# Start-up of the first norm: DMA load order, product staged in a PSUM bank, and rearranged Vector and Scalar preambles

A Trainium2 kernel in raw Bass, reviewed for correctness before it was run.

## The reference

~~~python
import jax, jax.numpy as jnp
from jax import lax
import numpy as np
D_MODEL = 1024
BATCH = 1
SEQ = 512
DEPTH = 2
MIX_WIDTH = D_MODEL
CONV_WIDTH = MIX_WIDTH // 2
CONV_GROUPS = 8
CONV_K = 3
RET_HEADS = 4
RET_WIDTH = MIX_WIDTH - CONV_WIDTH
RET_HEAD_DIM = RET_WIDTH // RET_HEADS
CHUNK = 128
D_FF = 4 * D_MODEL
ROPE_BASE = 10000.0
EPS = 1e-6
N_MOD = 6
IN_SIZES = (CONV_WIDTH, CONV_WIDTH, CONV_WIDTH, RET_WIDTH, RET_WIDTH, RET_WIDTH, RET_WIDTH)
IN_COLS = sum(IN_SIZES)
IN_SPLITS = [int(s) for s in np.cumsum(IN_SIZES)[:-1]]
kernel_name = "hybrid_shortconv_retention_adaln_trunk"
def rms_norm(x, g):
    xf = x.astype(jnp.float32)
    y = xf * lax.rsqrt(jnp.mean(xf * xf, axis=-1, keepdims=True) + EPS)
    return (y * g.astype(jnp.float32)).astype(x.dtype)
def rope_tables(t, d):
    inv_freq = ROPE_BASE ** (-jnp.arange(0, d, 2, dtype=jnp.float32) / d)
    ang = jnp.arange(t, dtype=jnp.float32)[:, None] * inv_freq[None, :]
    return jnp.cos(ang), jnp.sin(ang)
def apply_rope(u, cos, sin):
    half = u.shape[-1] // 2
    u1, u2 = u[..., :half], u[..., half:]
    cs, sn = cos[None, :, None, :], sin[None, :, None, :]
    return jnp.concatenate([u1 * cs - u2 * sn, u1 * sn + u2 * cs], axis=-1)
def short_conv(u, w):
    return lax.conv_general_dilated(
        u, w[:, None, :].astype(u.dtype), window_strides=(1,),
        padding=[(CONV_K - 1, 0)], dimension_numbers=('NWC', 'WIO', 'NWC'),
        feature_group_count=u.shape[-1])
def retention_chunkwise(q, k, v):
    b, t, h, d = q.shape
    n = t // CHUNK
    log_g = jnp.log1p(-jnp.exp2(-5.0 - jnp.arange(h, dtype=jnp.float32)))
    idx = jnp.arange(CHUNK, dtype=jnp.float32)
    diff = idx[:, None] - idx[None, :]
    causal = diff >= 0
    inner_decay = jnp.where(causal[None],
                            jnp.exp(log_g[:, None, None] * jnp.where(causal, diff, 0.0)[None]),
                            0.0)
    xi = jnp.exp(log_g[:, None] * (idx + 1.0)[None])
    zeta = jnp.exp(log_g[:, None] * (CHUNK - 1.0 - idx)[None])
    chunk_decay = jnp.exp(log_g * CHUNK)
    qc = q.reshape(b, n, CHUNK, h, d)
    kc = k.reshape(b, n, CHUNK, h, d)
    vc = v.reshape(b, n, CHUNK, h, d)
    scores = jnp.einsum('bnihd,bnjhd->bnhij', qc, kc) * inner_decay[None, None]
    inner = jnp.einsum('bnhij,bnjhe->bnihe', scores, vc)
    kv = jnp.einsum('bnjhd,bnjhe,hj->nbhde', kc, vc, zeta)
    def step(state, kv_n):
        return state * chunk_decay[None, :, None, None] + kv_n, state
    _, states = lax.scan(step, jnp.zeros((b, h, d, d), jnp.float32), kv)
    cross = jnp.einsum('bnihd,nbhde,hi->bnihe', qc, states, xi)
    return (inner + cross).reshape(b, t, h, d)
def setup_inputs(seed: int = 0) -> dict:
    key = jax.random.key(seed)
    ks = jax.random.split(key, 14)
    f32 = jnp.float32
    x = jax.random.normal(ks[0], (BATCH, SEQ, D_MODEL), f32)
    c = jax.random.normal(ks[1], (BATCH, D_MODEL), f32)
    norm1_g = 1.0 + 0.05 * jax.random.normal(ks[2], (DEPTH, D_MODEL), f32)
    w_in = jax.random.normal(ks[3], (DEPTH, D_MODEL, IN_COLS), f32) * D_MODEL ** -0.5
    conv_w = jax.random.normal(ks[4], (DEPTH, CONV_K, CONV_WIDTH), f32) * CONV_K ** -0.5
    ret_norm_g = 1.0 + 0.05 * jax.random.normal(ks[5], (DEPTH, RET_WIDTH), f32)
    w_out = jax.random.normal(ks[6], (DEPTH, MIX_WIDTH, D_MODEL), f32) * MIX_WIDTH ** -0.5
    norm2_g = 1.0 + 0.05 * jax.random.normal(ks[7], (DEPTH, D_MODEL), f32)
    w_up = jax.random.normal(ks[8], (DEPTH, D_MODEL, D_FF), f32) * D_MODEL ** -0.5
    w_down = jax.random.normal(ks[9], (DEPTH, D_FF, D_MODEL), f32) * D_FF ** -0.5
    w_ada = jax.random.normal(ks[10], (DEPTH, D_MODEL, N_MOD * D_MODEL), f32) * (0.5 * D_MODEL ** -0.5)
    b_ada = 0.02 * jax.random.normal(ks[11], (DEPTH, N_MOD * D_MODEL), f32)
    final_g = 1.0 + 0.05 * jax.random.normal(ks[12], (D_MODEL,), f32)
    return {"x": x, "c": c, "norm1_g": norm1_g, "w_in": w_in, "conv_w": conv_w,
            "ret_norm_g": ret_norm_g, "w_out": w_out, "norm2_g": norm2_g,
            "w_up": w_up, "w_down": w_down, "w_ada": w_ada, "b_ada": b_ada,
            "final_g": final_g}
def reference(x, c, norm1_g, w_in, conv_w, ret_norm_g, w_out, norm2_g,
              w_up, w_down, w_ada, b_ada, final_g):
    b, t, _ = x.shape
    cos, sin = rope_tables(t, RET_HEAD_DIM)
    c_act = jax.nn.silu(c)
    for l in range(DEPTH):
        mod = (c_act @ w_ada[l] + b_ada[l])[:, None, :]
        sh1, sc1, g1, sh2, sc2, g2 = jnp.split(mod, N_MOD, axis=-1)
        h = rms_norm(x, norm1_g[l]) * (1.0 + sc1) + sh1
        proj = h @ w_in[l]
        cb, cc, cu, q, k, v, gr = jnp.split(proj, IN_SPLITS, axis=-1)
        y_conv = cb * short_conv(cc * cu, conv_w[l])
        qh = apply_rope(q.astype(jnp.float32).reshape(b, t, RET_HEADS, RET_HEAD_DIM), cos, sin)
        kh = apply_rope(k.astype(jnp.float32).reshape(b, t, RET_HEADS, RET_HEAD_DIM), cos, sin)
        kh = kh * (RET_HEAD_DIM ** -0.5)
        vh = v.astype(jnp.float32).reshape(b, t, RET_HEADS, RET_HEAD_DIM)
        o = retention_chunkwise(qh, kh, vh)
        mu = jnp.mean(o, axis=-1, keepdims=True)
        var = jnp.mean(jnp.square(o - mu), axis=-1, keepdims=True)
        o = ((o - mu) * lax.rsqrt(var + EPS)).reshape(b, t, RET_WIDTH)
        o = (o * ret_norm_g[l].astype(jnp.float32)).astype(x.dtype)
        y_ret = jax.nn.silu(gr) * o
        mix = jnp.concatenate([y_conv, y_ret], axis=-1) @ w_out[l]
        x = x + g1 * mix
        h2 = rms_norm(x, norm2_g[l]) * (1.0 + sc2) + sh2
        x = x + g2 * (jnp.square(jax.nn.relu(h2 @ w_up[l])) @ w_down[l])
    return rms_norm(x, final_g)
_drawn_inputs = setup_inputs
def setup_inputs(seed=0):
    import zlib
    import numpy as np
    out = dict(_drawn_inputs(seed))
    spreads = {}
    factors = {'ret_norm_g': 5.365}
    for name, (base, spread) in spreads.items():
        noise = np.random.default_rng([zlib.crc32(name.encode()), seed]).standard_normal(out[name].shape)
        drawn = base * np.exp(spread * noise) if base else spread * noise
        out[name] = __import__('jax').numpy.asarray(drawn.astype(out[name].dtype))
    for name, factor in factors.items():
        out[name] = (out[name] * factor).astype(out[name].dtype)
    return out
~~~

## The kernel before

This version passed the check below.

Parts that the change does not touch are left out, as marked.

~~~python
from contextlib import ExitStack
import concourse.bass as bass
from concourse import mybir
P = 128
D = 1024
T = 512
DEPTH = 2
KT = D // P
HEADS = 4
EPS = 1e-6
SLOTS = 4
UNITS = 100
STEPS = UNITS // SLOTS
MODS = 6 * KT
TOKEN_TILES = T // P
HALVES = (slice(0, T // 2), slice(T // 2, T))
WHOLE = slice(0, T)
HALVES_D = (slice(0, D // 2), slice(D // 2, D))
SQ_MIX, SQ_MLP = 4 + 2 * 4, 6 + 2 * 2
SQ = SQ_MIX + SQ_MLP
FIRST_MODS = 2 * KT
HALF_TILES = 16
U_V, U_QK, U_HEAD, U_OUT = 0, 4, 12, 28
U_UP = (36, 68)
U_DOWN = (52, 84)
EA_QK, EA_HEAD, EA_UP = 0, 8, (16, 32)
EA = 48
ED_HEAD, ED_OUT, ED_DOWN = 0, 8, (20, 28)
ED = 38
XS_H, XS_Y, XS_H2, XS_U = 0, 16, 24, (40, 56)
XS = 72
C_G1, C_G2, C_CONV, C_RET = 0, 8, 16, 28
PARAMS = 32
M_GATE1, M_SH2, M_SC2, M_GATE2 = range(2 * KT, MODS, KT)
F32 = mybir.dt.float32
F32R = mybir.dt.float32r
ALU = mybir.AluOpType
ACT = mybir.ActivationFunctionType
AX_X = mybir.AxisListType.X
def trunk(nc, xT, c_cols, weights, ada, params, bias, final_g, identity, tables, outT):
    with ExitStack() as ctx:
        def sb(name, shape, dt=F32):
            return ctx.enter_context(nc.sbuf_tensor(name, shape, dt))
        def sem(name):
            return ctx.enter_context(nc.semaphore(name))
        arena_at = -(-nc.sbuf_base // 32) * 32
        arena = sb("arena", [P, 16, D])
        over = [arena_at]
        def view(name, shape, dt=F32):
            size = 4
# ... lines 51 to 97 left out
        sc_sum = sb("sc_sum", [P, KT])
        sc_bias = sb("sc_bias", [P, KT])
        warm = sb("warm", [P, 1])
        gm = sb("gm", [P, 2, KT])
        eps = sb("eps", [P, 1])
        vsum = sb("vsum", [P, HEADS])
        ones = sb("ones", [P, P])
        mean_d = sb("mean_d", [P, 1])
        mean_e = sb("mean_e", [P, P], F32R)
        buf_a = sb("buf_a", [P, 2, T])
        buf_b = sb("buf_b", [P, 2, T])
        ring = [buf_a[:, 0, :], buf_a[:, 1, :], buf_b[:, 0, :], buf_b[:, 1, :]]
        ssum = sb("ssum", [P, T])
        std = sb("std", [P, TOKEN_TILES])
        rstd = sb("rstd", [P, TOKEN_TILES])
        z = sb("z", [P, T + 2])
        ps = ctx.enter_context(nc.psum_tensor("ps", [P, 8, T], F32))
        S_BANK = (4, 5, 6, 6)
        S_COL = (0, 0, 0, 256)
        S_AT = (0, 512, 896, 1152)
        STAT, RMS, O = 4, 5, 7
        OUT_BANK = ((6, 7, 0, 1), (2, 3, 6, 7))
        QK_BANK = (6, 7, 2, 3)
        DOWN_BANK = ((2, 3), (6, 7))
        rinv = ps[:, RMS, :]
        c_row = ps[:, 6:8, :].rearrange("p a t -> p (a t)")
        squared = [ps[:, i, :] for i in range(4)]
        c_in, par_in, rope_in, decay_in = sem("c_in"), sem("par_in"), sem("rope_in"), sem("decay_in")
        x_in = [sem(f"x_in{i}") for i in range(2)]
        sh_in = [sem(f"sh_in{i}") for i in range(KT)]
        sc_in = [sem(f"sc_in{i}") for i in range(KT)]
        w_in = [sem(f"w_in{i}") for i in range(SLOTS)]
        ada_in = [sem(f"ada_in{i}") for i in range(SLOTS)]
        consts = sem("consts")
        c_exp, c_step, c_ps, c_ready = sem("c_exp"), sem("c_step"), sem("c_ps"), sem("c_ready")
        w_hi_done = sem("w_hi_done")
        w_lo_done = sem("w_lo_done")
        pe_half = sem("pe_half")
        pe_unit = sem("pe_unit")
        ada_done = sem("ada_done")
        x_squared, x_added = sem("x_squared"), sem("x_added")
        sh_product, sh_summed, sh_ready = sem("sh_product"), sem("sh_summed"), sem("sh_ready")
        sc_summed = sem("sc_summed")
        mod_added = sem("mod_added")
        evac_act = sem("evac_act")
        evac_dve = sem("evac_dve")
        xs_hi, xs_lo = sem("xs_hi"), sem("xs_lo")
        sq_ready = sem("sq_ready")
        ssum_added = sem("ssum_added")
        ssum_clear = sem("ssum_clear")
        stat_ps, norm_std, norm_r, rinv_ps = sem("stat_ps"), sem("norm_std"), sem("norm_r"), sem("rinv_ps")
        gm_ready = sem("gm_ready")
        xr_ready = sem("xr_ready")
        rope_step = sem("rope_step")
        rope_done = sem("rope_done")
# ... lines 153 to 162 left out
        out_ready, out_done = sem("out_ready"), sem("out_done")
        block = ctx.enter_context(nc.Block())
        def below(value, limit, size=1):
            return nc.s_assert_within(value, 0, limit - size,
                                      skip_runtime_bounds_check_because="under If(l < DEPTH - 1) or If(h < HEADS - 1)")
        @block.sync
        def _(sp):
            def load_weight(l, step, j):
                u = l * UNITS + step * SLOTS + (SLOTS + j)
                sp.wait_ge(w_lo_done, u + 1)
                sp.dma_start(w_raw[:, j, :], weights[bass.ds(below(u, DEPTH * UNITS), 1), :, :].rearrange("a p n -> p (a n)")
                             ).then_inc(w_in[j], 16)
            def load_ada(b, slot, since):
                sp.wait_ge(ada_done, b + (SLOTS - since + 1))
                sp.dma_start(ada_raw[:, slot, :],
                             ada[bass.ds(below(b + FIRST_MODS, DEPTH * MODS), 1), :, :].rearrange("a p n -> p (a n)")
                             ).then_inc(ada_in[slot], 16)
            def load_step(l, step, adas, b, since=SLOTS):
                for j in range(SLOTS):
                    load_weight(l, step, j)
                    for a in range(j * adas // SLOTS, (j + 1) * adas // SLOTS):
                        load_ada(b + a, a % since, since)
            sp.dma_start(c_col[:, 0, :], c_cols).then_inc(c_in, 16)
            sp.dma_start(ident[:], identity).then_inc(c_in, 16)
            for i in range(2):
                sp.dma_start(x[:, 4 * i:4 * i + 4, :], xT[4 * i:4 * i + 4, :, :].rearrange("k p t -> p k t")
                             ).then_inc(x_in[i], 16)
            for j in range(SLOTS):
                sp.dma_start(w_raw[:, j, :], weights[j, :, :]).then_inc(w_in[j], 16)
            sp.dma_start(par[:], params).then_inc(par_in, 16)
            sp.dma_start(bia[:], bias).then_inc(par_in, 16)
            sp.dma_start(fin_g[:], final_g).then_inc(par_in, 16)
            for i in range(KT):
                sp.dma_start(arena[:, 2 * i, :], ada[2 * i, :, :]).then_inc(sh_in[i], 16)
                sp.dma_start(arena[:, 2 * i + 1, :], ada[2 * i + 1, :, :]).then_inc(sc_in[i], 16)
            sp.wait_ge(w_lo_done, 2 * SLOTS)
            with sp.Fori(0, DEPTH) as l:
                b0 = l * MODS
                for j in range(SLOTS):
                    load_weight(l, 0, j)
                with sp.If(l < 1):
                    at = slice(HEADS * T, HEADS * T + 2 * T)
                    sp.dma_start(tab[:, at], tables[:, at]).then_inc(rope_in, 16)
                for j in range(SLOTS):
                    load_ada(b0 + j, j, SLOTS)
                with sp.If(l < 1):
                    at = slice(0, HEADS * T)
                    sp.dma_start(tab[:, at], tables[:, at]).then_inc(decay_in, 16)
                load_step(l, 1, 4, b0 + 4)
                load_step(l, 2, 4, b0 + 8)
                with sp.Fori(0, HEADS) as i:
                    load_step(l, i + 3, 2, b0 + i * 2 + 12, since=2)
                for j in range(SLOTS):
                    load_weight(l, 7, j)
                    load_ada(b0 + (20 + j), j, 2 if j < 2 else SLOTS)
                load_step(l, 8, 0, 0)
                with sp.Fori(0, 4) as i:
                    load_step(l, i + 9, 2, b0 + i * 2 + 24, since=2)
                with sp.Fori(0, 8) as i:
                    load_weight(l, i + 13, 0)
                    load_weight(l, i + 13, 1)
                    with sp.If(l < DEPTH - 1):
# ... lines 225 to 232 left out
            for half, at in enumerate(HALVES):
                for k in range(0, KT, 2):
                    sp.wait_ge(out_ready, half * KT + k + 2)
                    sp.dma_start(outT[k:k + 2, :, at].rearrange("k p t -> p k t"), x[:, k:k + 2, at]
                                 ).then_inc(out_done, 16)
            sp.wait_ge(out_done, 16 * KT)
        @block.tensor
        def _(pe):
# ... lines 241 to 246 left out
            def unit(u, j, bank, hi, lo, k0=0, first=True, last=True):
                pe.wait_ge(w_lo_done, u + (SLOTS + 1))
                for k in range(KT):
                    mm = three(bank, j, k, hi[:, k0 + k, :], lo[:, k0 + k, :], first and k == 0, last and k == KT - 1)
                mm.then_inc(pe_unit, 1)
            def unit_half(j, bank, half, hi, lo, k0=0, first=True, last=True):
                for k in range(KT):
                    mm = three(bank, j, k, hi[:, k0 + k, :], lo[:, k0 + k, :], first and k == 0, last and k == KT - 1,
                               HALVES[half])
                if half:
                    mm.then_inc(pe_unit, 1)
                elif last:
                    mm.then_inc(pe_half, 1)
            def mean_squares(n, half, added, tiles=2):
                pe.wait_ge(ssum_added, added + 2)
                for t in range(half * 2, half * 2 + tiles):
                    mm = nc.tensor.matmul(ps[:, STAT, t:t + 1], ssum[:, t * P:(t + 1) * P], mean_d[:],
                                          start=True, stop=True, skip_group_check=True)
                mm.then_inc(stat_ps, 1)
            def spread(n, half, at):
                pe.wait_ge(norm_r, n * 4 + half * 2)
                nc.tensor.matmul(ps[:, RMS, at], ones[:], ssum[:, at], start=True, stop=True).then_inc(rinv_ps, 1)
            def v_tile(k, t, units, start, last):
                a, b = units
# ... lines 271 to 275 left out
                return nc.tensor.matmul(out, hl, wh, start=False, stop=last, skip_group_check=True)
            def v_end(k0, tiles, xs=None):
                for units in ((0, 2), (2, 4)):
                    for k in range(k0, KT):
                        if xs is not None and units[0] == 0:
                            pe.wait_ge(xs_lo, xs + (k + 1))
                        for t in tiles:
                            mm = v_tile(k, t, units, False, k == KT - 1)
                            if k == KT - 1 and t < 3 and units[0]:
                                mm.then_inc(v_ready, 1)
                    mm.then_inc(pe_unit, 2)
            def v_step(u, xs, n, added):
                for units in ((0, 2), (2, 4)):
                    for j in range(*units):
                        pe.wait_ge(w_lo_done, u + (j + SLOTS + 1))
                    for part in ([0, 1],) if units[0] == 0 else ([0], [1]):
                        for k in range(KT):
                            if units[0] == 0:
                                pe.wait_ge(xs_lo, xs + (k + 1))
                            for t in part:
                                mm = v_tile(k, t, units, units[0] == 0 and k == 0, k == KT - 1)
                        if units[0]:
                            mm.then_inc(v_ready, 1)
                        if part == [0, 1]:
                            mean_squares(n, 1, added)
# ... lines 301 to 303 left out
                for k in range(4):
                    pe.wait_ge(xs_lo, xs + (KT + k + 1))
                    for t in (2, 3):
                        v_tile(k, t, (0, SLOTS), k == 0, False)
                v_end(4, (2, 3), xs + KT)
            def first_step(u, xs, n, added):
                def product(half, j, k):
                    return three(j, j, k, h_hi[:, k, :], h_lo[:, k, :], half == 0 and k == 0, k == KT - 1, HALVES[half])
                for j in range(2):
                    pe.wait_ge(w_lo_done, u + (j + SLOTS + 1))
                    for k in range(4):
                        if j == 0:
                            pe.wait_ge(xs_lo, xs + (k + 1))
                        product(0, j, k)
                for k in range(4, KT):
# ... lines 319 to 358 left out
            with pe.Fori(0, DEPTH) as l:
# ... lines 360 to 366 left out
                with pe.Fori(0, HEADS) as h:
# ... lines 368 to 397 left out
                    nc.tensor.matmul(ps[:, STAT, :], mean_e[:], osq_hi[:], start=True, stop=False)
                    nc.tensor.matmul(ps[:, STAT, :], mean_e[:], osq_lo[:], start=False, stop=True).then_inc(var_ps, 1)
                    pe.wait_ge(evac_dve, ed + h * 2 + 2)
                    unit(uh + 3, 3, 3, h_hi, h_lo)
                for k0, k1 in ((0, 6), (6, KT)):
                    for j in range(SLOTS):
                        if k0 == 0:
                            pe.wait_ge(w_lo_done, u0 + (U_OUT + j + SLOTS + 1))
                        for k in range(k0, k1):
                            if j == 0:
                                pe.wait_ge(xs_lo, xs + (XS_Y + k + 1))
                            mm = three(j, j, k, y_hi[:, k, :], y_lo[:, k, :], k == 0, k == KT - 1)
                        if k0:
                            mm.then_inc(pe_unit, 1)
                n, added = l * 2 + 1, l * SQ
                for half in range(2):
                    for j in range(SLOTS):
                        if half == 0:
                            pe.wait_ge(w_lo_done, u0 + (U_OUT + SLOTS + j + SLOTS + 1))
                        if half or j >= 2:
                            pe.wait_ge(evac_dve, ed + (2 + ED_OUT + (j + 3 if half else j - 1)))
                        unit_half(j, OUT_BANK[half][j], half, y_hi, y_lo)
                        if half and j == 0:
# ... lines 421 to 423 left out
                for half in range(2):
# ... lines 425 to 432 left out
                    with pe.Fori(0, 4 - half) as i:
                        for m in range(2):
                            pe.wait_ge(evac_act, ea + (EA_UP[half] + 15 + m))
                            pe.wait_ge(evac_dve, ed + i * 2 + (ED_DOWN[half] + m + 1))
                            for kk in range(2):
                                pe.wait_ge(xs_lo, xs + (XS_U[half] + 8 * (kk + 1)))
                                unit(u0 + i * SLOTS + (U_DOWN[half] + 2 * m + kk), 2 * m + kk, 2 + m, u_hi, u_lo,
                                     k0=8 * kk, first=(kk == 0), last=(kk == 1))
# ... lines 441 to 460 left out
        def _(act):
            def split_hi(l, step, j):
                u = l * UNITS + step * SLOTS + (SLOTS + j)
                act.wait_ge(w_in[j], (l * STEPS + step) * 16 + 32)
                act.wait_ge(pe_unit, u + 1)
                nc.scalar.copy(w_hi[:, j, :], w_raw[:, j, :]).then_inc(w_hi_done, 1)
            def pe_has(l, u):
                act.wait_ge(pe_unit, l * UNITS + u + (SLOTS + 1))
# ... lines 469 to 473 left out
            def norm_root(n, half, tiles=2):
                act.wait_ge(stat_ps, n * 2 + half)
                t = slice(half * 2, half * 2 + 2) if tiles == 2 else slice(0, tiles)
                nc.scalar.activation(std[:, t], ps[:, STAT, t], ACT.Sqrt, bias=eps[:, 0:1]).then_inc(norm_std, 1)
            def high(n, which, half, k):
                shift = 2 * k if which == 0 else M_SH2 + k
                act.wait_ge(xr_ready, n * 16 + (half * KT + k - 7))
                nc.scalar.activation(h_hi[:, k, HALVES[half]], ring[k % 4][:, HALVES[half]], ACT.Identity,
                                     bias=mod[:, shift:shift + 1]).then_inc(xs_hi, 1)
            def square(added, s, xk, at=WHOLE):
                act.wait_ge(ssum_added, added + s + 1)
# ... lines 485 to 490 left out
                norm_root(n, 0)
                split_hi(l, step, 0)
                split_hi(l, step, 1)
                tiles(0, 1)
                squares(1)
                tiles(2, 3)
                squares(2)
                tiles(4)
                split_hi(l, step, 2)
                tiles(5, 6)
                squares(3)
                tiles(7)
                split_hi(l, step, 3)
                norm_root(n, 1)
                for k in range(KT):
                    high(n, which, 1, k)
            act.sem_inc(std_ready, 1)
            act.wait_ge(c_in, 32)
            nc.scalar.activation(c_col[:, 1, :], c_col[:, 0, :], ACT.Exp, scale=-1.0).then_inc(c_exp, 1)
            act.wait_ge(consts, 1)
            nc.scalar.activation(warm[:], eps[:], ACT.Sqrt)
            nc.scalar.activation(mean_e[:], ones[:], ACT.Copy, scale=1.0 / P).then_inc(mean_ready, 1)
            for m in range(KT):
                act.wait_ge(x_in[m // 4], 16)
                if m >= 4:
                    act.wait_ge(x_added, max(m - 4, 1))
                nc.scalar.activation(squared[m % 4] if m else ssum[:], x[:, m, :], ACT.Square).then_inc(x_squared, 1)
                if m in (4, 6):
                    i = m // 2 - 2
                    act.wait_ge(c_ps, i + 1)
                    nc.scalar.copy(c_act[:, HALVES_D[i]], ps[:, 6 + i, :]).then_inc(c_ready, 1)
            def first_split(j):
                act.wait_ge(w_in[j], 16)
                nc.scalar.copy(w_hi[:, j, :], w_raw[:, j, :]).then_inc(w_hi_done, 1)
            def first_shift(k):
                act.wait_ge(sh_product, k + 1)
                nc.scalar.activation(arena[:, 2 * k, :], arena[:, 2 * k, :], ACT.Identity,
                                     accum_out=sh_sum[:, k:k + 1]).then_inc(sh_summed, 1)
                act.wait_ge(sh_summed, k + 1)
                nc.scalar.activation(mod[:, 2 * k:2 * k + 1], sh_sum[:, k:k + 1], ACT.Identity,
                                     bias=bia[:, 2 * k:2 * k + 1]).then_inc(sh_ready, 1)
            def first_high(k):
                act.wait_ge(xr_ready, k + 1)
                act.wait_ge(sh_ready, k + 1)
                nc.scalar.activation(h_hi[:, k, :], ring[k % 4], ACT.Identity, bias=mod[:, 2 * k:2 * k + 1]
                                     ).then_inc(xs_hi, 2)
            first_split(0)
            first_split(1)
            norm_root(0, 1, TOKEN_TILES)
            first_split(2)
            first_split(3)
            act.wait_ge(par_in, 48)
            for k in range(KT):
                first_shift(k)
                first_high(k)
            with act.Fori(0, DEPTH) as l:
                for j in range(SLOTS):
                    split_hi(l, 0, j)
                for i in range(2):
                    for j in range(SLOTS):
                        bank = QK_BANK[j]
                        pe_has(l, i * 4 + (U_QK + j))
                        act.wait_ge(rope_done, l * 8 + i * 4 + (j + 1))
                        nc.scalar.copy(buf_b[0:64, j % 2, :], ps[64:128, bank, :])
                        nc.scalar.copy(buf_b[64:128, j % 2, :], ps[0:64, bank, :])
                        nc.scalar.copy(buf_a[:, j % 2, :], ps[:, bank, :]).then_inc(evac_act, 1)
                        split_hi(l, i + 1, j)
                        if i == 1 and j == 1:
                            qk_high(l, 0)
                with act.Fori(0, HEADS) as h:
                    n = l * HEADS + h
                    pe_has(l, h * 4 + U_HEAD)
                    nc.scalar.activation(egr[:], ps[:, 0, :], ACT.Exp, scale=-1.0)
                    nc.scalar.copy(gr[:], ps[:, 0, :]).then_inc(evac_act, 1)
                    split_hi(l, h + 3, 0)
                    pe_has(l, h * 4 + (U_HEAD + 1))
                    nc.scalar.copy(cc, ps[:, 1, :]).then_inc(evac_act, 1)
                    split_hi(l, h + 3, 1)
                    act.wait_ge(rope_done, l * 8 + 10)
                    act.wait_ge(o_ps, n + 2)
                    nc.scalar.activation(buf_a[:, 0, :], ps[:, O, :], ACT.Square).then_inc(osq_ready, 1)
                    act.wait_ge(osq_ready, n + 1)
                    nc.scalar.copy(osq_hi[:], buf_a[:, 0, :]).then_inc(osq_hi_done, 1)
                    split_hi(l, h + 3, 2)
                    act.wait_ge(var_ps, n + 1)
                    nc.scalar.activation(buf_a[:, 1, :], ps[:, STAT, :], ACT.Sqrt, bias=eps[:, 0:1]).then_inc(std_ready, 1)
                    with act.If(h < HEADS - 1):
                        qk_high(l, below(h + 1, HEADS))
                    act.wait_ge(evac_dve, l * ED + h * 2 + (ED_HEAD + 4))
                    nc.scalar.copy(y_hi[:, bass.ds(h * 2, 1), :].rearrange("p a t -> p (a t)"), conv).then_inc(xs_hi, 1)
                    act.wait_ge(gate_step, n * 3 + 3)
                    nc.scalar.copy(y_hi[:, bass.ds(h * 2 + 1, 1), :].rearrange("p a t -> p (a t)"), buf_b[:, 1, :]
# ... lines 583 to 630 left out
        def _(dve):
# ... lines 632 to 644 left out
            def add_bias(pair, col):
                dve.wait_ge(ada_done, pair * 2 + (SLOTS + 2))
                nc.vector.tensor_tensor(mod[:, bass.ds(col, 2)], ada_sum[:],
                                        bia[:, bass.ds(below(pair * 2 + FIRST_MODS, DEPTH * MODS, 2), 2)],
                                        ALU.add).then_inc(mod_added, 1)
            def early_ada(l, b):
                pair = l * (MODS // 2) + b // 2
# ... lines 652 to 661 left out
            def xs_low(l, i, out, full, hi):
                dve.wait_ge(xs_hi, l * XS + i + 1)
                nc.vector.tensor_tensor(out, full, hi.bitcast(F32), ALU.subtract).then_inc(xs_lo, 1)
            def norm_scale(n, half, tiles=2):
                t0 = half * 2 if tiles == 2 else 0
                dve.wait_ge(norm_std, n * 2 + half)
                nc.vector.reciprocal(rstd[:, t0:t0 + tiles], std[:, t0:t0 + tiles]).then_inc(norm_r, 1)
                dve.wait_ge(norm_r, n * 4 + (half * 2 - 1))
                nc.vector.tensor_tensor(ssum[:, t0 * P:(t0 + tiles) * P].rearrange("p (a b) -> p a b", b=P),
                                        ident[:].unsqueeze(1).to_broadcast([P, tiles, P]),
                                        rstd[:, t0:t0 + tiles].unsqueeze(2).to_broadcast([P, tiles, P]), ALU.mult
                                        ).then_inc(norm_r, 1)
            def norm_gain(n, which, scale, g):
                nc.vector.scalar_tensor_tensor(out=gm[:, which, :], in0=scale, scalar=1.0, in1=g,
                                               op0=ALU.add, op1=ALU.mult).then_inc(gm_ready, 1)
            def product(xs, n, which, half, k):
                if k == 0:
                    dve.wait_ge(gm_ready, n + (KT - 1) + 1)
                    dve.wait_ge(rinv_ps, n * 2 + half)
                if k >= 4:
                    dve.wait_ge(xs_lo, xs + (half * KT + k - 3))
                at = HALVES[half]
                nc.vector.scalar_tensor_tensor(out=ring[k % 4][:, at], in0=x[:, k, at], scalar=gm[:, which, k:k + 1],
                                               in1=rinv[:, at], op0=ALU.mult, op1=ALU.mult).then_inc(xr_ready, 1)
            def low(xs, which, half, k):
                shift = 2 * k if which == 0 else M_SH2 + k
                at = HALVES[half]
                dve.wait_ge(xs_hi, xs + (half * KT + k + 1))
                nc.vector.scalar_tensor_tensor(out=h_lo[:, k, at], in0=ring[k % 4][:, at],
                                               scalar=mod[:, shift:shift + 1], in1=h_hi[:, k, at].bitcast(F32),
                                               op0=ALU.add, op1=ALU.subtract).then_inc(xs_lo, 1)
            def between(l, step, xs, n, which, rest):
                def tiles(half, *ks):
# ... lines 695 to 714 left out
            def final(half):
                at = HALVES[half]
                dve.wait_ge(rinv_ps, 4 * DEPTH + half)
                for k in range(KT):
                    nc.vector.scalar_tensor_tensor(out=x[:, k, at], in0=x[:, k, at], scalar=fin_g[:, k:k + 1],
                                                   in1=rinv[:, at], op0=ALU.mult, op1=ALU.mult).then_inc(out_ready, 1)
            def qk_low(l, h):
                dve.wait_ge(qk_hi_done, l * HEADS + h + 1)
# ... lines 723 to 726 left out
            def center_v(l, i, t):
                if t < 3:
                    dve.wait_ge(v_ready, l * 3 + (t + 1))
                else:
                    pe_has(l, U_V + 3)
                dve.wait_ge(v_centered, l * TOKEN_TILES + (i + 1))
                vp = ps[:, t, :].rearrange("p (h e) -> p h e", e=P)
                nc.vector.tensor_reduce(vsum[:], vp, AX_X, ALU.add).then_inc(v_summed, 1)
                dve.wait_ge(v_summed, l * TOKEN_TILES + (i + 1))
                nc.vector.scalar_tensor_tensor(
                    out=v_tok[:, :, t * P:(t + 1) * P], in0=vsum[:].unsqueeze(2).to_broadcast([P, HEADS, P]),
                    scalar=-1.0 / P, in1=vp, op0=ALU.mult, op1=ALU.add).then_inc(v_centered, 1)
            def residual(m, bank, gate_col, at=WHOLE):
                xm = x[:, bass.ds(m, 1), at].rearrange("p a t -> p (a t)")
                nc.vector.scalar_tensor_tensor(out=xm, in0=ps[:, bank, at], scalar=mod[:, bass.ds(m + gate_col, 1)],
                                               in1=xm, op0=ALU.mult, op1=ALU.add).then_inc(evac_dve, 1)
            dve.sem_inc(w_lo_done, SLOTS)
            dve.sem_inc(ada_done, SLOTS)
            dve.sem_inc(evac_dve, 2)
            dve.sem_inc(mod_added, KT)
            for s in (v_centered, o_read, conv_step):
                dve.sem_inc(s, 1)
            nc.vector.memset(eps[:], EPS)
            nc.vector.memset(z[:], 0.0)
            nc.vector.memset(mean_d[:], 1.0 / D)
            nc.vector.memset(ones[:], 1.0).then_inc(consts, 1)
            dve.wait_ge(c_exp, 1)
            nc.vector.tensor_scalar(c_col[:, 1, :], c_col[:, 1, :], 1.0, None, ALU.add).then_inc(c_step, 1)
            dve.wait_ge(c_step, 1)
            nc.vector.reciprocal(c_col[:, 1, :], c_col[:, 1, :]).then_inc(c_step, 1)
            dve.wait_ge(c_step, 2)
            nc.vector.tensor_tensor(c_col[:, 1, :], c_col[:, 0, :], c_col[:, 1, :], ALU.mult).then_inc(c_step, 1)
            dve.wait_ge(c_step, 3)
            for i in range(2):
                at = slice(i * TOKEN_TILES, (i + 1) * TOKEN_TILES)
                nc.vector.tensor_tensor(ada_raw[:, 0, HALVES_D[i]].rearrange("p (a b) -> p a b", b=P),
                                        ident[:].unsqueeze(1).to_broadcast([P, KT // 2, P]),
                                        c_col[:, 1, at].unsqueeze(2).to_broadcast([P, KT // 2, P]), ALU.mult
                                        ).then_inc(c_step, 1)
            for m in range(1, KT):
                dve.wait_ge(x_squared, m + 1)
                if m > 1:
                    dve.wait_ge(x_added, m - 1)
                nc.vector.tensor_tensor(ssum[:], ssum[:], squared[m % 4], ALU.add
                                        ).then_inc(x_added, 1)
            dve.wait_ge(par_in, 48)
            nc.vector.tensor_scalar(sc_bias[:], bia[:, 1:2 * KT:2], 1.0, None, ALU.add).then_inc(sc_summed, 1)
            dve.wait_ge(c_ready, 2)
            def first_scale(k):
                dve.wait_ge(sc_in[k], 16)
                nc.vector.tensor_tensor_reduce(out=arena[:, 2 * k + 1, :], in0=arena[:, 2 * k + 1, :], in1=c_row,
                                               scale=1.0, scalar=0.0, op0=ALU.mult, op1=ALU.add,
                                               accum_out=sc_sum[:, k:k + 1]).then_inc(sc_summed, 1)
            def first_gain(k):
                dve.wait_ge(sc_summed, k + 2)
                nc.vector.scalar_tensor_tensor(out=gm[:, 0, k:k + 1], in0=sc_sum[:, k:k + 1], scalar=sc_bias[:, k:k + 1],
                                               in1=par[:, C_G1 + k:C_G1 + k + 1], op0=ALU.add, op1=ALU.mult
                                               ).then_inc(gm_ready, 1)
            def first_product(k):
                if k == 0:
                    dve.wait_ge(rinv_ps, 1)
                if k >= 4:
                    dve.wait_ge(xs_lo, 2 * k - 6)
                dve.wait_ge(gm_ready, k + 1)
                nc.vector.scalar_tensor_tensor(out=ring[k % 4], in0=x[:, k, :], scalar=gm[:, 0, k:k + 1],
                                               in1=rinv, op0=ALU.mult, op1=ALU.mult).then_inc(xr_ready, 1)
            def first_low(k):
                dve.wait_ge(xs_hi, 2 * k + 2)
                nc.vector.scalar_tensor_tensor(out=h_lo[:, k, :], in0=ring[k % 4], scalar=mod[:, 2 * k:2 * k + 1],
                                               in1=h_hi[:, k, :].bitcast(F32), op0=ALU.add, op1=ALU.subtract
                                               ).then_inc(xs_lo, 2)
            def first_split(j):
                dve.wait_ge(w_hi_done, j + 1)
                nc.vector.tensor_tensor(w_lo[:, j, :], w_raw[:, j, :], w_hi[:, j, :].bitcast(F32), ALU.subtract
                                        ).then_inc(w_lo_done, 1)
            first_split(0)
            norm_scale(0, 1, TOKEN_TILES)
            first_scale(0)
            first_gain(0)
            first_split(3)
            first_scale(1)
            first_gain(1)
            for k in range(KT):
                first_product(k)
                if k + 2 < KT:
                    first_scale(k + 2)
                    first_gain(k + 2)
                first_low(k)
            with dve.Fori(0, DEPTH) as l:
                split_lo(l, 0, 0)
                split_lo(l, 0, 1)
                for i in range(2):
                    center_v(l, i, 2 + i)
                    split_lo(l, 0, 2 + i)
                center_v(l, 2, 0)
                center_v(l, 3, 1)
                for j in range(SLOTS):
                    early_ada(l, j)
                for j in range(SLOTS):
                    split_lo(l, 1, j)
                    early_ada(l, 4 + j)
                for j in range(SLOTS):
                    split_lo(l, 2, j)
                    if j == 2:
                        qk_low(l, 0)
                    early_ada(l, 8 + j)
                dve.wait_ge(decay_in, 16)
                with dve.Fori(0, HEADS) as h:
                    n = l * HEADS + h
# ... lines 836 to 852 left out
                    dve.wait_ge(conv_step, n * 3 + 1)
                    nc.vector.tensor_tensor(z[:, 2:T + 2], ps[:, 2, :], cc, ALU.mult).then_inc(evac_dve, 1)
                    split_lo(l, h + 3, 2)
                    tap = [par[:, bass.ds(l * PARAMS + h * 3 + (C_CONV + t), 1)] for t in range(3)]
                    dve.wait_ge(evac_dve, l * ED + h * 2 + (2 + ED_HEAD + 1))
                    dve.wait_ge(xs_lo, l * XS + h * 2 + XS_Y)
                    nc.vector.tensor_scalar(conv, z[:, 0:T], tap[0], None, ALU.mult).then_inc(conv_step, 1)
                    for t in (1, 2):
                        dve.wait_ge(conv_step, n * 3 + (t + 1))
                        nc.vector.scalar_tensor_tensor(out=conv, in0=z[:, t:t + T], scalar=tap[t], in1=conv,
                                                       op0=ALU.mult, op1=ALU.add).then_inc(conv_step, 1)
                    dve.wait_ge(var_ps, n + 1)
                    nc.vector.scalar_tensor_tensor(out=buf_b[:, 1, :], in0=ps[:, O, :],
                                                   scalar=par[:, bass.ds(l * PARAMS + h + C_RET, 1)], in1=gr[:],
                                                   op0=ALU.mult, op1=ALU.mult).then_inc(o_read, 1)
                    dve.wait_ge(std_ready, n + 2)
                    nc.vector.scalar_tensor_tensor(out=egr[:], in0=egr[:], scalar=1.0, in1=buf_a[:, 1, :],
                                                   op0=ALU.add, op1=ALU.mult).then_inc(gate_step, 1)
                    with dve.If(h < HEADS - 1):
                        qk_low(l, below(h + 1, HEADS))
                    dve.wait_ge(gate_step, n * 3 + 1)
                    nc.vector.reciprocal(buf_b[:, 0, :], egr[:]).then_inc(gate_step, 1)
                    pe_has(l, h * 4 + (U_HEAD + 3))
                    dve.wait_ge(conv_step, n * 3 + 4)
                    nc.vector.tensor_tensor(conv, ps[:, 3, :], conv, ALU.mult).then_inc(evac_dve, 1)
                    dve.wait_ge(gate_step, n * 3 + 2)
                    nc.vector.tensor_tensor(buf_b[:, 1, :], buf_b[:, 1, :], buf_b[:, 0, :], ALU.mult
# ... lines 880 to 1067 left out
def kernel(x, c, norm1_g, w_in, conv_w, ret_norm_g, w_out, norm2_g, w_up, w_down, w_ada, b_ada, final_g):
# ... lines 1069 to 1091 left out
    aps = {k: nc.dram_tensor(k, v.shape, mybir.dt.from_np(v.dtype), kind="ExternalInput").ap()
           for k, v in arrays.items()}
    outT = nc.dram_tensor("outT", (KT, P, T), F32, kind="ExternalOutput").ap()
# ... lines 1095 to 1098 left out
~~~

## The change

The change shortens the time before the first matmuls. The parameters and the first two scale rows are loaded ahead of the weights, and the Vector engine starts the modulation dot products and the norm earlier. The first normalised product is kept in the PSUM statistics bank, idle at that point, instead of the four-buffer SBUF ring. Broadcast `tensor_tensor` and one-column `scalar_tensor_tensor` forms become `tensor_scalar` with per-partition scalars, and the Scalar engine runs all squares before its `c_act` copies.

~~~diff
--- before.py
+++ after.py
@@ -19,8 +19,9 @@
 SQ_MIX, SQ_MLP = 4 + 2 * 4, 6 + 2 * 2
 SQ = SQ_MIX + SQ_MLP
 FIRST_MODS = 2 * KT
 HALF_TILES = 16
+SCALES_FIRST = 2
 U_V, U_QK, U_HEAD, U_OUT = 0, 4, 12, 28
 U_UP = (36, 68)
 U_DOWN = (52, 84)
 EA_QK, EA_HEAD, EA_UP = 0, 8, (16, 32)
@@ -121,8 +122,9 @@
         DOWN_BANK = ((2, 3), (6, 7))
         rinv = ps[:, RMS, :]
         c_row = ps[:, 6:8, :].rearrange("p a t -> p (a t)")
         squared = [ps[:, i, :] for i in range(4)]
+        xr = ps[:, STAT, :]
         c_in, par_in, rope_in, decay_in = sem("c_in"), sem("par_in"), sem("rope_in"), sem("decay_in")
         x_in = [sem(f"x_in{i}") for i in range(2)]
         sh_in = [sem(f"sh_in{i}") for i in range(KT)]
         sc_in = [sem(f"sc_in{i}") for i in range(KT)]
@@ -186,16 +188,21 @@
             sp.dma_start(ident[:], identity).then_inc(c_in, 16)
             for i in range(2):
                 sp.dma_start(x[:, 4 * i:4 * i + 4, :], xT[4 * i:4 * i + 4, :, :].rearrange("k p t -> p k t")
                              ).then_inc(x_in[i], 16)
+            def load_scale(k):
+                sp.dma_start(arena[:, 2 * k + 1, :], ada[2 * k + 1, :, :]).then_inc(sc_in[k], 16)
+            sp.dma_start(par[:], params).then_inc(par_in, 16)
+            sp.dma_start(bia[:], bias).then_inc(par_in, 16)
+            for k in range(SCALES_FIRST):
+                load_scale(k)
             for j in range(SLOTS):
                 sp.dma_start(w_raw[:, j, :], weights[j, :, :]).then_inc(w_in[j], 16)
-            sp.dma_start(par[:], params).then_inc(par_in, 16)
-            sp.dma_start(bia[:], bias).then_inc(par_in, 16)
             sp.dma_start(fin_g[:], final_g).then_inc(par_in, 16)
-            for i in range(KT):
-                sp.dma_start(arena[:, 2 * i, :], ada[2 * i, :, :]).then_inc(sh_in[i], 16)
-                sp.dma_start(arena[:, 2 * i + 1, :], ada[2 * i + 1, :, :]).then_inc(sc_in[i], 16)
+            for k in range(KT):
+                sp.dma_start(arena[:, 2 * k, :], ada[2 * k, :, :]).then_inc(sh_in[k], 16)
+                if k + SCALES_FIRST < KT:
+                    load_scale(k + SCALES_FIRST)
             sp.wait_ge(w_lo_done, 2 * SLOTS)
             with sp.Fori(0, DEPTH) as l:
                 b0 = l * MODS
                 for j in range(SLOTS):
@@ -514,12 +521,11 @@
                 act.wait_ge(x_in[m // 4], 16)
                 if m >= 4:
                     act.wait_ge(x_added, max(m - 4, 1))
                 nc.scalar.activation(squared[m % 4] if m else ssum[:], x[:, m, :], ACT.Square).then_inc(x_squared, 1)
-                if m in (4, 6):
-                    i = m // 2 - 2
-                    act.wait_ge(c_ps, i + 1)
-                    nc.scalar.copy(c_act[:, HALVES_D[i]], ps[:, 6 + i, :]).then_inc(c_ready, 1)
+            for i in range(2):
+                act.wait_ge(c_ps, i + 1)
+                nc.scalar.copy(c_act[:, HALVES_D[i]], ps[:, 6 + i, :]).then_inc(c_ready, 1)
             def first_split(j):
                 act.wait_ge(w_in[j], 16)
                 nc.scalar.copy(w_hi[:, j, :], w_raw[:, j, :]).then_inc(w_hi_done, 1)
             def first_shift(k):
@@ -531,15 +537,14 @@
                                      bias=bia[:, 2 * k:2 * k + 1]).then_inc(sh_ready, 1)
             def first_high(k):
                 act.wait_ge(xr_ready, k + 1)
                 act.wait_ge(sh_ready, k + 1)
-                nc.scalar.activation(h_hi[:, k, :], ring[k % 4], ACT.Identity, bias=mod[:, 2 * k:2 * k + 1]
+                nc.scalar.activation(h_hi[:, k, :], xr, ACT.Identity, bias=mod[:, 2 * k:2 * k + 1]
                                      ).then_inc(xs_hi, 2)
             first_split(0)
-            first_split(1)
             norm_root(0, 1, TOKEN_TILES)
-            first_split(2)
-            first_split(3)
+            for j in (1, 2, 3):
+                first_split(j)
             act.wait_ge(par_in, 48)
             for k in range(KT):
                 first_shift(k)
                 first_high(k)
@@ -768,45 +773,51 @@
                 if m > 1:
                     dve.wait_ge(x_added, m - 1)
                 nc.vector.tensor_tensor(ssum[:], ssum[:], squared[m % 4], ALU.add
                                         ).then_inc(x_added, 1)
-            dve.wait_ge(par_in, 48)
-            nc.vector.tensor_scalar(sc_bias[:], bia[:, 1:2 * KT:2], 1.0, None, ALU.add).then_inc(sc_summed, 1)
-            dve.wait_ge(c_ready, 2)
             def first_scale(k):
                 dve.wait_ge(sc_in[k], 16)
                 nc.vector.tensor_tensor_reduce(out=arena[:, 2 * k + 1, :], in0=arena[:, 2 * k + 1, :], in1=c_row,
                                                scale=1.0, scalar=0.0, op0=ALU.mult, op1=ALU.add,
                                                accum_out=sc_sum[:, k:k + 1]).then_inc(sc_summed, 1)
             def first_gain(k):
                 dve.wait_ge(sc_summed, k + 2)
-                nc.vector.scalar_tensor_tensor(out=gm[:, 0, k:k + 1], in0=sc_sum[:, k:k + 1], scalar=sc_bias[:, k:k + 1],
-                                               in1=par[:, C_G1 + k:C_G1 + k + 1], op0=ALU.add, op1=ALU.mult
-                                               ).then_inc(gm_ready, 1)
+                nc.vector.tensor_scalar(gm[:, 0, k:k + 1], sc_sum[:, k:k + 1], sc_bias[:, k:k + 1],
+                                        par[:, C_G1 + k:C_G1 + k + 1], ALU.add, ALU.mult).then_inc(gm_ready, 1)
             def first_product(k):
                 if k == 0:
                     dve.wait_ge(rinv_ps, 1)
-                if k >= 4:
-                    dve.wait_ge(xs_lo, 2 * k - 6)
+                else:
+                    dve.wait_ge(xs_lo, 2 * k)
                 dve.wait_ge(gm_ready, k + 1)
-                nc.vector.scalar_tensor_tensor(out=ring[k % 4], in0=x[:, k, :], scalar=gm[:, 0, k:k + 1],
+                nc.vector.scalar_tensor_tensor(out=xr, in0=x[:, k, :], scalar=gm[:, 0, k:k + 1],
                                                in1=rinv, op0=ALU.mult, op1=ALU.mult).then_inc(xr_ready, 1)
             def first_low(k):
                 dve.wait_ge(xs_hi, 2 * k + 2)
-                nc.vector.scalar_tensor_tensor(out=h_lo[:, k, :], in0=ring[k % 4], scalar=mod[:, 2 * k:2 * k + 1],
+                nc.vector.scalar_tensor_tensor(out=h_lo[:, k, :], in0=xr, scalar=mod[:, 2 * k:2 * k + 1],
                                                in1=h_hi[:, k, :].bitcast(F32), op0=ALU.add, op1=ALU.subtract
                                                ).then_inc(xs_lo, 2)
             def first_split(j):
                 dve.wait_ge(w_hi_done, j + 1)
                 nc.vector.tensor_tensor(w_lo[:, j, :], w_raw[:, j, :], w_hi[:, j, :].bitcast(F32), ALU.subtract
                                         ).then_inc(w_lo_done, 1)
+            def first_norm():
+                dve.wait_ge(norm_std, 1)
+                nc.vector.reciprocal(rstd[:], std[:]).then_inc(norm_r, 1)
+                dve.wait_ge(norm_r, 1)
+                for t in range(TOKEN_TILES):
+                    mm = nc.vector.tensor_scalar(ssum[:, t * P:(t + 1) * P], ident[:], rstd[:, t:t + 1], None, ALU.mult)
+                mm.then_inc(norm_r, 1)
+            dve.wait_ge(c_ready, 2)
+            first_scale(0)
+            dve.wait_ge(par_in, 48)
+            nc.vector.tensor_scalar(sc_bias[:], bia[:, 1:2 * KT:2], 1.0, None, ALU.add).then_inc(sc_summed, 1)
+            first_norm()
+            first_scale(1)
+            first_gain(0)
+            first_gain(1)
             first_split(0)
-            norm_scale(0, 1, TOKEN_TILES)
-            first_scale(0)
-            first_gain(0)
             first_split(3)
-            first_scale(1)
-            first_gain(1)
             for k in range(KT):
                 first_product(k)
                 if k + 2 < KT:
                     first_scale(k + 2)
~~~

## The check

The check is the build for the chip, then a run in the instruction-level simulator with its race detector on. The run must end, and the outputs must be finite and agree with the reference within bounds. The ways it can end:

A. it passes
B. a data race: two accesses to the same memory (SBUF, PSUM or DRAM) that nothing orders, a PSUM bank conflict among them
C. a semaphore race: a wait that different increments can meet, or an increment or clear that is not ordered with a wait and can change what the wait sees
D. deadlock or hang: instructions wait on each other for ever, whether the build finds the cycle, the simulator stops, or the run times out
E. NaN or inf turns up in an output or on the way
F. wrong values: finite, but they differ from the reference by more than the check allows
G. a read of memory that was never written or still holds another tile's data, or an access out of bounds
H. the build refuses the kernel: no space, an operand or instruction that the hardware rules do not allow, or a check of the builder such as low-precision accumulation
I. the chip stops the program with an error

## The review, before the run

**Bank 4 as `xr` (highest risk).** `xr = ps[:, STAT, :]` shares its bank with the mean squares.
- PE writes columns 0–3, and ACT reads them in `norm_root(0, 1, TOKEN_TILES)` after `stat_ps`. DVE passes `dve.wait_ge(norm_std, 1)` in `first_norm` before any `first_product`, so the old contents are dead.
- `first_product(k)` writes all 512 columns, so no unwritten word is read.
- ACT reads after `act.wait_ge(xr_ready, k + 1)`. DVE's `first_low(k)` reads after `dve.wait_ge(xs_hi, 2 * k + 2)`, which also proves that ACT has finished.
- The next overwrite waits `dve.wait_ge(xs_lo, 2 * k)`. Each `first_low` adds 2, so 2k means `first_low(k-1)` is done. One buffer therefore replaces four safely, with less overlap.
- Between product and low, DVE runs `first_scale(k + 2)` on banks 6 and 7 while ACT reads bank 4. `rinv` is bank 5, and the V tiles use banks 0–3.
- The next visible PE uses of bank 4 are the scores and the variance. Both need Q and K, which follow V, and V needs the final `xs_lo` of 16.

**PSUM operand rule.** The Trainium skill's PSUM page allows a Vector instruction one tensor input from PSUM. `first_product` has only `rinv` there, `first_low` only `xr`, and `first_scale` only `c_row`. Outputs to PSUM are fp32.

**`sc_summed`.** The order is `first_scale(0)` → 1, `sc_bias` → 2, `first_scale(1)` → 3. `first_gain(0)` waits for 2 and so has both operands; `first_gain(1)` waits for 3. Later, gain k waits for k+2, which is the bias plus k+1 scales. All increments come from one in-order engine, so swapping the first two is harmless.

**`norm_r`.** The reciprocal gives 1, and the last of four `tensor_scalar` writes gives 2. The total matches the old `norm_scale`, so later waits such as `n * 4 + (half * 2 - 1)` still hold. Signalling only on the last write matches the checked pattern of two `buf_b` copies followed by `buf_a ... .then_inc(evac_act, 1)`. The overwrite of `ssum` follows PE's statistics read through `stat_ps` and `norm_std`.

**`c_row` and `c_act`.** ACT copies banks 6 and 7 after the squares, and DVE waits `c_ready` 2 before `first_scale(0)`. DVE produced the diagonal (`c_step`) before its additions, so there is no cycle. The squares wait for the loads of `x` (`x_in`) and, from `m` = 4, for `x_added`, which among the squares needs only earlier ones.

**Deadlock walk.** DVE: additions, `c_ready`, `sc_in[0]`, `par_in`, `norm_std`, `sc_in[1]`, `w_hi_done` 1 then 4, `rinv_ps`. ACT: squares, copies, split 0, root, splits 1–3. The root needs only PE statistics of `ssum`. No visible edge runs from it to a weight split, so moving split 1 behind it is safe.

**DMA.** Scales 0 and 1 come first, then 2–7 through `k + SCALES_FIRST < KT`; shifts 0–7 are all loaded. Each has its own semaphore. `par_in` still gets three increments and is waited at the full 48. These arena loads had no waits before either, so their order never protected anything.

**`w_lo_done`.** DVE visibly does only splits 0 and 3, so splits 1 and 2 must be on an engine left out. Split 0 now comes later. A consumer expecting exactly count 5 from DVE could be misled, but the old code showed no ordering between the two engines either. Sync waits for `2 * SLOTS`, which needs all four.

**Operands and numerics.** `tensor_scalar` with two fp32 `[P, 1]` scalars of one dtype is legal by the skill's Vector page. `(sc_sum + sc_bias) * g` and `ident * rstd` are the same arithmetic as before. No SBUF is added, and the first phase no longer touches `ring`.

**Least trusted place:** the PE preamble that is left out. An extra matmul into bank 4 during the first products would collide with `xr`. Nothing visible suggests one.

A 90%, B 4%, C 1.5%, D 1.5%, E 0.5%, F 1%, G 0.5%, H 0.8%, I 0.2%.

Forecast: A.

## The result

The version passed the check. It also gave the right result on a Trainium2 chip.

## An earlier try

An earlier version of this change failed with a data race:

~~~text
PsumBankConflict: PSUM bank conflict (core 0): DVE READ(ps) and the earlier Activation READ(ps) both use PSUM bank 6, partitions 0-31, and nothing orders them: the earlier instruction is Activation instruction #12 and engine DVE is only synchronized with Activation instructions through #11. Two engines may not access one 2048-byte PSUM bank within the same 32-partition quadrant at the same time, reads included and whether or not their bytes overlap (here partitions 0-127 on Activation and 0-127 on DVE): the bank is one single-ported RAM per partition and the hardware does not arbitrate. On trn2 the NEFF runs to completion and NRT reports TRAINIUM_NC_ERROR_TYPE_PSUM_COLLISION (NRT_EXEC_COMPLETED_WITH_ERR, code 1004), a colliding read can return corrupted data and a colliding Activation or DVE write is mostly dropped; measured for every pairing of a PE write, an Activation read or write and a DVE read or write in one block, clean across quadrants and across banks. Order the two with a semaphore wait, or put them on different banks. (neuron-cc's scheduler fences such pairs, in a pass concourse does not run; Tile serializes the accesses to each PSUM bank.)
[cut]
~~~

From that version to this one:

~~~diff
--- before.py
+++ after.py
@@ -780,18 +780,20 @@
                                                scale=1.0, scalar=0.0, op0=ALU.mult, op1=ALU.add,
                                                accum_out=sc_sum[:, k:k + 1]).then_inc(sc_summed, 1)
             def first_gain(k):
                 dve.wait_ge(sc_summed, k + 2)
                 nc.vector.tensor_scalar(gm[:, 0, k:k + 1], sc_sum[:, k:k + 1], sc_bias[:, k:k + 1],
                                         par[:, C_G1 + k:C_G1 + k + 1], ALU.add, ALU.mult).then_inc(gm_ready, 1)
             def first_product(k):
                 if k == 0:
                     dve.wait_ge(rinv_ps, 1)
+                else:
+                    dve.wait_ge(xs_lo, 2 * k)
                 dve.wait_ge(gm_ready, k + 1)
                 nc.vector.scalar_tensor_tensor(out=xr, in0=x[:, k, :], scalar=gm[:, 0, k:k + 1],
                                                in1=rinv, op0=ALU.mult, op1=ALU.mult).then_inc(xr_ready, 1)
             def first_low(k):
                 dve.wait_ge(xs_hi, 2 * k + 2)
                 nc.vector.scalar_tensor_tensor(out=h_lo[:, k, :], in0=xr, scalar=mod[:, 2 * k:2 * k + 1],
                                                in1=h_hi[:, k, :].bitcast(F32), op0=ALU.add, op1=ALU.subtract
                                                ).then_inc(xs_lo, 2)
             def first_split(j):
@@ -799,19 +801,19 @@
                 nc.vector.tensor_tensor(w_lo[:, j, :], w_raw[:, j, :], w_hi[:, j, :].bitcast(F32), ALU.subtract
                                         ).then_inc(w_lo_done, 1)
             def first_norm():
                 dve.wait_ge(norm_std, 1)
                 nc.vector.reciprocal(rstd[:], std[:]).then_inc(norm_r, 1)
                 dve.wait_ge(norm_r, 1)
                 for t in range(TOKEN_TILES):
                     mm = nc.vector.tensor_scalar(ssum[:, t * P:(t + 1) * P], ident[:], rstd[:, t:t + 1], None, ALU.mult)
                 mm.then_inc(norm_r, 1)
-            dve.wait_ge(c_ps, 2)
+            dve.wait_ge(c_ready, 2)
             first_scale(0)
             dve.wait_ge(par_in, 48)
             nc.vector.tensor_scalar(sc_bias[:], bia[:, 1:2 * KT:2], 1.0, None, ALU.add).then_inc(sc_summed, 1)
             first_norm()
             first_scale(1)
             first_gain(0)
             first_gain(1)
             first_split(0)
             first_split(3)
~~~

## Which parts matter

Each of these was run through the same check:

- the change without its part at lines 518 to 541 (from `if m in (4, 6):`) of the kernel before: read memory that it had not written, or went out of bounds ("RuntimeError: Attempt to read data for sbuf tensor buf_a (id: 50) accessed memory that's uninitialized")
- the change without its part at lines 795 to 808 (from `nc.vector.scalar_tensor_tensor(out=h_lo[:, k, :], in0=ring[k % 4], sca`) of the kernel before: deadlocked ("DeadlockException: Deadlock detected! / simulate(): machine quiescent with 10 timeline(s) still parked — deadlock: /   core 0 I-3020: parked on SemWait { wait: SyncWait { sync_type: semaphore, id: 159, ant_name: Some("xr_ready"), wait_mode: sem_ge_imm, wait_value: Some(1), wait_reg: None }, receive_overhead_ns: 4 }")

## Why

**Banks 6 and 7.** PE fills them, ACT copies them to `c_act`, and DVE reads them as `c_row` in `first_scale`. `dve.wait_ge(c_ready, 2)` orders the last two, because `c_ready` rises on ACT's copies.

The earlier try had `dve.wait_ge(c_ps, 2)` in that place. The values were then in the bank, since PE had finished, but ACT's copy could still be reading. The detector refused it as DVE READ against Activation READ on bank 6. ACT's code order is three instructions (`Exp`, `warm`, `mean_e`), eight squares, then the copies, so counted from one the first copy is #12. DVE was synchronised through #11, the last square, by `dve.wait_ge(x_squared, m + 1)` at m = 7. The Trainium skill's PSUM page says that two reads from different engines in one bank and quadrant collide too.

**Bank 4, `xr`.** ACT reads the mean squares there in `norm_root`. DVE passes `dve.wait_ge(norm_std, 1)` in `first_norm` before any product overwrites them. In each trip ACT reads after `act.wait_ge(xr_ready, k + 1)`, and `first_low(k)` waits `xs_hi` 2k + 2, so ACT's read is over before DVE reads. Between product and low DVE touches banks 6 and 7 through `first_scale(k + 2)`, not bank 4.

**The single buffer.** `dve.wait_ge(xs_lo, 2 * k)` before product k means that `first_low(k - 1)` is complete, as each low adds 2. ACT's read is already ordered ahead of product k, because DVE's program order puts `first_low(k - 1)` first and that waits on `xs_hi`. The wait therefore adds completion of DVE's own read before DVE's overwrite. The earlier try lacked it as well, but the report printed concerns bank 6. Leaving out this wait alone was not run.

**Writer and readers must move together.** Without the part at lines 518 to 541, `first_high` still reads `ring[k % 4]`, while DVE writes `xr`. That run read uninitialised `buf_a`, the storage of `ring[0]` and `ring[1]`. It does not show whether moving the copies or splits on ACT matters.

**The count of `sc_summed`.** Here the increments are `first_scale(0)` = 1, `sc_bias` = 2, `first_scale(1)` = 3, and gain k waits for k + 2. Without the part at lines 795 to 808, the old `sc_bias` line stays deleted and the new one is absent. DVE's code order is then `first_scale(0)`, `first_gain(0)`, and only later `first_scale(1)`. `first_gain(0)` waits for 2 with 1 delivered, and the next increment lies behind it on the same engine. ACT's `first_high(0)` waits for `xr_ready` 1, which `first_product(0)` would give after that gain. The report shows a wait for `xr_ready` 1 without naming the engine; that it is ACT's, and DVE's parking place, are read from the code.

**Norm.** `first_norm` raises `norm_r` to 2, as `norm_scale` did. The reads of `ssum` by PE precede its overwrite through `stat_ps` and `norm_std`. The arithmetic of `first_gain` and the diagonal is unchanged.

**Operands.** `first_product`, `first_low` and `first_scale` each have only one PSUM input (`rinv`, `xr`, `c_row`).

**Not settled.** No run isolates the DMA order, the `tensor_scalar` forms, or the single `norm_r` increment on the last of four writes. PE's preamble and the other splits of `w_lo` are in lines left out; only the pass speaks for them.

## On a chip

The version gave the right result on a Trainium2 chip, so correctness there is shown for that run; whether the start became shorter rests on nothing shown. A right output alone would be weaker proof of bank ordering than the detector's pass, since by the skill's PSUM page a collision depends on the two accesses overlapping in time.

## The review in hindsight

The forecast was right. The step that decided it is "ACT copies banks 6 and 7 after the squares, and DVE waits `c_ready` 2 before `first_scale(0)`": the earlier try differed at that wait and failed on that bank. The `sc_summed` count 1, 2, 3 was also the point on which the second left-out run turned.

There is one small omission. The review put bank 4 first in order of risk and gave the ordering of `c_row` reads one sentence, without saying that a wait on `c_ps` would leave two readers unordered. Its account of the single buffer holds: it takes the end of ACT's read from `xs_hi`, and the end of `first_low(k-1)` from `xs_lo` 2k.

## What to carry to other kernels

When two engines read the same PSUM bank, wait for the other reader to finish, not only for the producer; a read against a read in the same 32-partition quadrant counts as a conflict. When a staging buffer moves, check that every reader on every engine moves with its writer. When an instruction that feeds a counting semaphore is deleted or moved, recount each wait, since one missing increment can park an in-order engine in front of the instruction that would have supplied the next one.
